# A change to a kernel

A Trainium2 kernel in Tile for eight cores. Each change is traced through the code before it is run; then its result is given, and at the end why.

## The inputs

From the reference program:

~~~python
D_MODEL = 1024
BATCH = 1
SEQ = 256
DEPTH = 2
MLA_HEADS = 6
MLA_NOPE = 64
MLA_ROPE = 32
MLA_V = 64
MLA_Q_RANK = 256
MLA_KV_RANK = 128
ATTN_Q_BLOCK = 128
RET_HEADS = 5
RET_DK = 64
RET_DV = 64
RET_CHUNK = 128
MOBA_HEADS = 5
MOBA_DH = 64
MOBA_BLOCK = 256
MOBA_TOPK = 3
MOBA_Q_CHUNK = 64
ROPE_THETA = 10000.0
LN_EPS = 1e-5
RMS_EPS = 1e-6
D_FF = 2816
N_EXPERTS = 8
TOP_K = 2
D_FF_EXPERT = 3584
DN_ALPHA = (2 * DEPTH) ** 0.25
DN_BETA = (8 * DEPTH) ** -0.25
W_MLA_OUT = MLA_HEADS * MLA_V
W_RET_OUT = RET_HEADS * RET_DV
W_MOBA_OUT = MOBA_HEADS * MOBA_DH
MIX_WIDTH = W_MLA_OUT + W_RET_OUT + W_MOBA_OUT
IN_SIZES = (MLA_Q_RANK, MLA_KV_RANK, MLA_ROPE,
            RET_HEADS * RET_DK, RET_HEADS * RET_DK, RET_HEADS * RET_DV, RET_HEADS * RET_DV,
            MOBA_HEADS * MOBA_DH, MOBA_HEADS * MOBA_DH, MOBA_HEADS * MOBA_DH)
D_IN = sum(IN_SIZES)
N_DENSE = (DEPTH + 1) // 2
N_MOE = DEPTH // 2
kernel_name = "hymba_mla_retnet_moba_deepnorm_moe"
~~~

The reference program's inputs, by name, type and shape, before any split over the cores:

~~~text
x: bfloat16 [1, 256, 1024]
ln_emb_g: bfloat16 [1024]
ln_emb_b: bfloat16 [1024]
w_in: bfloat16 [2, 1024, 2656]
q_norm_g: bfloat16 [2, 256]
kv_norm_g: bfloat16 [2, 128]
w_uq: bfloat16 [2, 256, 576]
w_ukv: bfloat16 [2, 128, 768]
beta_mla: bfloat16 [2, 384]
beta_moba: bfloat16 [2, 320]
w_o: bfloat16 [2, 1024, 1024]
ln1_g: bfloat16 [2, 1024]
ln1_b: bfloat16 [2, 1024]
ffn_w_gate: bfloat16 [1, 1024, 2816]
ffn_w_up: bfloat16 [1, 1024, 2816]
ffn_w_down: bfloat16 [1, 2816, 1024]
router: bfloat16 [1, 1024, 8]
exp_w_gate: bfloat16 [1, 8, 1024, 3584]
exp_w_up: bfloat16 [1, 8, 1024, 3584]
exp_w_down: bfloat16 [1, 8, 3584, 1024]
ln2_g: bfloat16 [2, 1024]
ln2_b: bfloat16 [2, 1024]
~~~

## The kernel

This version passes the check below. Parts that the changes do not touch are left out, as marked.

~~~python
import contextlib
import itertools
import math
import numpy as np
import ml_dtypes
import concourse.bass as bass
from concourse import mybir
BF = mybir.dt.bfloat16
F32 = mybir.dt.float32
HF = mybir.dt.float16
ET = mybir.EngineType
ACT = mybir.ActivationFunctionType
OP = mybir.AluOpType
AX = mybir.AxisListType
GR = [list(range(8))]
A8 = ("core_a", "core_b", "hbm")
ALPHA = 4.0 ** 0.25
NARM = 128
MISC = 16
def input_shard_spec():
    return {
        "ffn_w_gate": (None, None, A8),
        "ffn_w_up": (None, None, A8),
        "ffn_w_down": (None, A8, None),
        "exp_w_gate": (None, ("core_a", "core_b"), None, "hbm"),
        "exp_w_up": (None, ("core_a", "core_b"), None, "hbm"),
        "exp_w_down": (None, ("core_a", "core_b"), "hbm", None),
    }
def kinds_of(r):
    return [["mla"] * 2, ["mla"] * 2, ["mla"] * 2, ["ret"] * 2, ["ret"] * 2, ["ret"], ["moba"] * 3, ["moba"] * 2][r]
def head_ids(r):
    first = [0, 2, 4, 0, 2, 4, 0, 3][r]
    return [first + i for i in range(len(kinds_of(r)))]
def out_row(r):
    return [0, 128, 256, 384, 512, 640, 704, 896][r]
def rope_np(dim):
    pos = np.arange(256, dtype=np.float32)
    inv = (10000.0 ** (-np.arange(0, dim, 2, dtype=np.float32) / dim)).astype(np.float32)
    ang = pos[None, :] * inv[:, None]
    c, s = np.cos(ang), np.sin(ang)
    return np.concatenate([c, c], 0), np.concatenate([-s, s], 0)
def tables():
    f = np.zeros((8, 128, 512 + 1152 + MISC), np.float32)
    b = np.zeros((8, 128, 128), np.float32)
    p = np.arange(128)
    q0, k0 = p[:, None], np.arange(128)[None, :]
    q1, k1 = 128 + p[:, None], np.arange(256)[None, :]
    for r in range(8):
        kinds, ids = kinds_of(r), head_ids(r)
        c, s = np.ones((128, 256), np.float32), np.zeros((128, 256), np.float32)
        if kinds[0] == "mla":
            cc, ss = rope_np(32)
            c, s = np.tile(cc, (4, 1)), np.tile(ss, (4, 1))
            for m in range(128):
                i = m % 32
                b[r, i if m < 64 else (i + 16) % 32, m] = 1.0
        else:
            cc, ss = rope_np(64)
            for h in range(min(len(kinds), 2)):
                if kinds[h] == "ret":
                    c[64 * h:64 * h + 64], s[64 * h:64 * h + 64] = cc, ss
            for m in range(128):
                b[r, (m // 64) * 64 + (m % 64 + 32) % 64, m] = 1.0
        f[r, :, 0:256], f[r, :, 256:512] = c, s
        for h in range(len(kinds)):
            t = f[r, :, 512 + 384 * h:512 + 384 * h + 384]
            if kinds[h] == "ret":
                lg = math.log(1.0 - 2.0 ** (-5.0 - ids[h]))
                d = np.arange(256)[None, :] - p[:, None]
                t[:, 0:256] = np.where(d >= 0, np.exp(lg * np.maximum(d, 0)) * 0.125, 0.0)
                d = np.arange(128)[None, :] - p[:, None]
                t[:, 256:384] = np.where(d >= 0, np.exp(lg * np.maximum(d, 0)) * 0.125, 0.0)
            else:
                sl = 2.0 ** (-8.0 * (ids[h] + 1.0) / 5) if kinds[h] == "moba" else 0.0
                t[:, 0:128] = np.where(k0 <= q0, -8.0 * sl * (q0 - k0), -1e30)
                t[:, 128:384] = np.where(k1 <= q1, -8.0 * sl * (q1 - k1), -1e30)
        m = f[r, :, 1664:]
        m[:, 0], m[:, 1], m[:, 2], m[:, 3] = 1e-6, 1e-5, 96e-6, 1e-5 / (ALPHA * ALPHA)
        grp = np.array([0, 0, 0, 1, 1, 1, 2, 2])[p // 16]
        m[:, 4] = np.array([128.0 / 384, 0.0, 128.0 / 320])[grp]
        m[:, 5] = np.array([1e-6, 1.0, 1e-6])[grp]
    return f, b.astype(ml_dtypes.bfloat16)
def consts():
    p = np.arange(128)
    ident = np.eye(128, dtype=np.float32)
    ones = np.ones((128, 128), np.float32)
    grp = np.array([0, 0, 0, 1, 1, 1, 2, 2])[p // 16]
    gsum = np.where((p[:, None] % 16 == p[None, :] % 16) & (grp[:, None] == grp[None, :]) & (grp[:, None] != 1), 1.0, 0.0)
    triu = np.where(p[:, None] < p[None, :], 1.0, 0.0)
    iota1 = np.tile(np.arange(1, 257, dtype=np.float32), (128, 1))
    i32 = np.arange(32)
    summ = [np.where(((p[:, None] % 16) * 2 + b) == i32[None, :], 1.0, 0.0) for b in range(2)]
    c = np.concatenate([ident, ones, gsum, triu, iota1] + summ, 1).astype(np.float32)
    m4 = np.where((p[:, None] % 32) == (p[None, :] % 32), 0.25, 0.0).astype(np.float32)
    return c.astype(ml_dtypes.bfloat16), m4
def kernel(tc, ins, outs):
    nc = tc.nc
    out = outs[0]
    pid = nc.partition_id()
# ... lines 100 to 105 left out
    V, S, T, G = nc.vector, nc.scalar, nc.tensor, nc.gpsimd
    const = tc.sbuf_pool(name="const", bufs=1)
    big = tc.sbuf_pool(name="big", bufs=1)
    work = tc.sbuf_pool(name="work", bufs=1)
    psum = tc.psum_pool(name="psum", bufs=4)
    with const as const, big as big, work as work, psum as psum, tc.manual_schedule(engines={ET.SP}):
# ... lines 112 to 114 left out
        def bank():
            t = pools[next(turn) % len(pools)].tile([128, 512], F32, name="ps")
            return t
        early0 = tc.sbuf_pool(name="early0", bufs=1)
        early1 = tc.sbuf_pool(name="early1", bufs=1, side="right")
        e1 = early1.__enter__()
        tabf = e1.tile([128, 1664], F32, name="tabf")
        misc = const.tile([128, MISC], F32, name="misc")
        tabb = const.tile([128, 128], BF, name="tabb")
        cst = const.tile([128, 832], BF, name="cst")
        m4 = const.tile([128, 128], F32, name="m4")
        g4 = const.tile([128, 4, 256], BF, name="g4")
        b4 = const.tile([128, 4, 256], BF, name="b4")
        ident, ones, gsum, triu = (cst[:, 128 * i:128 * i + 128] for i in range(4))
        iota1 = cst[:, 512:768]
        summ = [cst[:, 768 + 32 * b:800 + 32 * b] for b in range(2)]
        C_, S_ = tabf[:, 0:256], tabf[:, 256:512]
        eps6, eps5, eps96, epsa, rsc, rbi = (misc[:, i:i + 1] for i in range(6))
        zero = const.tile([128, 1], F32, name="zero")
        V.memset(zero[:], 0.0)
        eps5c = const.tile([128, 1], F32, name="eps5c")
        V.memset(eps5c[:], 1e-5)
        S.preload_act_table(ACT.Sqrt)
        va = const.tile([16, 128], BF, name="va")
        vb = const.tile([128, 128], BF, name="vb")
        vecA = const.tile([128, 16], F32, name="vecA")
        vecs = const.tile([128, 128], F32, name="vecs")
        G.memset(vb[:], 1.0)
        wg_e = big.tile([128, 2, 8, 1792], BF, name="wg_e")
        wu_e = big.tile([128, 2, 8, 1792], BF, name="wu_e")
        xb = [work.tile([128, 2056], HF, name=f"xT{i}") for i in range(2)]
        xT = [t[:, 0:2048].rearrange("p (k t) -> p k t", k=8) for t in xb]
        land = [t[:].rearrange("p (b f) -> p b f", b=2) for t in xb]
        part = work.tile([128, 2, 1028], HF, name="part")
        V.memset(part[:, :, 1024:1028], 0.0)
        wrt = const.tile([128, 8, 10], BF, name="wrt")
        eps_ = [early0.__enter__(), e1]
        ep = eps_[0]
        xem = tc.sbuf_pool(name="xem", bufs=1, side="right")
        xin = xem.__enter__().tile([128, 2, 1024], BF, name="xin")
        win = [eps_[l].tile([128, 8, 576], BF, name=f"win{l}") for l in range(2)]
        wor = [eps_[l].tile([128, 2, 1024], BF, name=f"wor{l}") for l in range(2)]
        wuq = [eps_[l].tile([128, 2, 192], BF, name=f"wuq{l}") for l in range(2)]
        wukv = [eps_[l].tile([128, 256], BF, name=f"wukv{l}") for l in range(2)]
        fg = ep.tile([128, 8, 352], BF, name="fg")
        fu = ep.tile([128, 8, 352], BF, name="fu")
        fd = ep.tile([128, 3, 1024], BF, name="fd")
        def gated(dst, src, after, eng=nc.sync):
            d = eng.dma_start(out=dst, in_=src)
            if after is not None:
                tc.add_manual_dep(d.ins, after.ins.name, mybir.DependencyInfo(mybir.DependencyClass.Sync, mybir.DependencyReason.DATA), reason="paced load")
        def pin(inst, after):
            tc.add_manual_dep(inst.ins, after.ins.name, mybir.DependencyInfo(mybir.DependencyClass.NoSync, mybir.DependencyReason.SCHED_ONLY), reason="order")
            return inst
# ... lines 169 to 175 left out
        G.dma_start(out=vb[96:100, :], in_=ins["q_norm_g"].rearrange("l (k f) -> (l k) f", f=128))
        G.dma_start(out=vb[100:102, :], in_=ins["kv_norm_g"][:, :])
        G.dma_start(out=vb[80:86, :], in_=ins["beta_mla"].rearrange("l (k f) -> (l k) f", f=128))
        G.dma_start(out=vb[64:66, :], in_=ins["beta_moba"][:, 0:128])
        G.dma_start(out=vb[66:68, 0:64], in_=ins["beta_moba"][:, 128:192])
        G.dma_start(out=vb[68:70, :], in_=ins["beta_moba"][:, 192:320])
        tf = tabf_d[bass.ds(pid, 1), :, :]
        G.dma_start(out=tabf[:, 0:512], in_=tf[:, :, 0:512].rearrange("o p f -> (o p) f"))
        G.dma_start(out=misc[:], in_=tf[:, :, 1664:1664 + MISC].rearrange("o p f -> (o p) f"))
        G.dma_start(out=tabb[:], in_=tabb_d[bass.ds(pid, 1), :, :].rearrange("o p f -> (o p) f"))
        def load_win(l):
            w = ins["w_in"][l].rearrange("(k p) c -> p k c", p=128)
            for arm in tc.SwitchCoreId([ET.SP], n=NARM):
                r = arm.logical % 8
                kinds, ids = kinds_of(r), head_ids(r)
                if kinds[0] == "mla":
                    nc.sync.dma_start(out=win[l][:, :, 0:416], in_=w[:, :, 0:416])
                    nc.sync.dma_start(out=wuq[l][:], in_=ins["w_uq"][l, :, 192 * r:192 * r + 192].rearrange("(k p) c -> p k c", p=128))
                    nc.sync.dma_start(out=wukv[l][:], in_=ins["w_ukv"][l, :, 256 * r:256 * r + 256])
                else:
                    w1 = 64 * len(ids)
                    base = (416 if kinds[0] == "ret" else 1696) + 64 * ids[0]
                    for c in range(4 if kinds[0] == "ret" else 3):
                        nc.sync.dma_start(out=win[l][:, :, w1 * c:w1 * c + w1], in_=w[:, :, base + 320 * c:base + 320 * c + w1])
                r0, nr = out_row(r), 64 * len(ids)
                nc.sync.dma_start(out=wor[l][0:min(nr, 128), 0, :], in_=ins["w_o"][l, r0:r0 + min(nr, 128), :])
                if nr > 128:
                    nc.sync.dma_start(out=wor[l][0:64, 1, :], in_=ins["w_o"][l, r0 + 128:r0 + 192, :])
        load_win(0)
        uq = [eps_[l].tile([128, 2, 256], BF, name=f"uq{l}") for l in range(2)]
        def prep_uq(l):
            for kt in range(2):
                src = wuq[l][:, kt, :].rearrange("p (h c) -> p h c", h=2)
                G.tensor_copy(uq[l][:, kt, 0:128].rearrange("p (h c) -> p h c", h=2), src[:, :, 0:64])
                G.tensor_copy(uq[l][:, kt, 128:192].rearrange("p (h c) -> p h c", h=2), src[:, :, 64:96])
                sw = uq[l][:, kt, 192:256].rearrange("p (h c) -> p h c", h=2)
                G.tensor_copy(sw[:, :, 0:16], src[:, :, 80:96])
                G.tensor_copy(sw[:, :, 16:32], src[:, :, 64:80])
        prep_uq(0)
        def load_ffn(after):
            gated(fg[:], ins["ffn_w_gate"][0].rearrange("(k p) c -> p k c", p=128), after)
            gated(fu[:], ins["ffn_w_up"][0].rearrange("(k p) c -> p k c", p=128), after)
            gated(fd[:, 0:2, :], ins["ffn_w_down"][0, 0:256, :].rearrange("(k p) c -> p k c", p=128), after)
            gated(fd[0:96, 2, :], ins["ffn_w_down"][0, 256:352, :], after)
        def load_late(after):
            for i, (gn, bn) in enumerate((("ln1_g", "ln1_b"), ("ln2_g", "ln2_b"))):
                for c in range(4):
                    for dst, nme in ((g4, gn), (b4, bn)):
                        gated(dst[32 * c:32 * c + 32, i::2, :], ins[nme][:, 256 * c:256 * c + 256].unsqueeze(0).broadcast_to([32, 2, 256]), after, G)
            gated(m4[:], m4_d[:, :], after, G)
            gated(wrt[:, :, 0:2], ins["router"][0, :, bass.ds((pid // 2) * 2, 2)].rearrange("(k p) e -> p k e", p=128), after, G)
            gated(wrt[:, :, 2:10], ins["router"][0].rearrange("(k p) e -> p k e", p=128), after, G)
        wd = {}
        def bulk_chunks():
            for e in range(2):
                for c in range(7):
                    sl = slice(256 * c, 256 * c + 256)
                    yield wg_e[:, e, :, sl], ins["exp_w_gate"][0, e, :, sl].rearrange("(k p) c -> p k c", p=128)
                    yield wu_e[:, e, :, sl], ins["exp_w_up"][0, e, :, sl].rearrange("(k p) c -> p k c", p=128)
                for c in range(7):
                    yield wd[e][:, 2 * c:2 * c + 2, :], ins["exp_w_down"][0, e, 256 * c:256 * c + 256, :].rearrange("(k p) c -> p k c", p=128)
        todo = list(range(42))
        chunks = bulk_chunks()
        def release(n, after=None):
            for dst, src in itertools.islice(chunks, n):
                todo.pop()
                gated(dst, src, after)
        def warm(src, n, after=None, w=256):
            pw = bank()
            for i in range(n):
                m = T.matmul(pw[:, 0:w], src[:, 0:128], src[:, 0:w], start=True, stop=True)
                if i == 0 and after is not None:
                    pin(m, after)
        with tc.sbuf_pool(name="emb", bufs=1, side="right") as em:
# ... lines 250 to 253 left out
            xn = em.tile([128, 2, 1024], HF, name="xn")
            for a in range(2):
                st = em.tile([128, 2, 6], F32, name=f"st{a}")
                mv = em.tile([128, 2], F32, name=f"mv{a}")
                rs = em.tile([128, 1], F32, name=f"rs{a}")
# ... lines 259 to 267 left out
            for kt in range(8):
# ... lines 269 to 273 left out
                if kt % 2:
                    S.activation(xT[0][:, kt, :], src, ACT.Identity, bias=vecA[:, 8 + kt:9 + kt], scale=vecA[:, kt:kt + 1])
                else:
                    V.tensor_scalar(xT[0][:, kt, :], src, vecA[:, kt:kt + 1], vecA[:, 8 + kt:9 + kt], OP.mult, OP.add)
        xem.__exit__(None, None, None)
        pv = bank()
        T.matmul(pv[:, 0:128], vb[:], ident, start=True, stop=True)
        i0 = V.tensor_copy(vecs[:], pv[:, 0:128])
        load_late(i0)
        load_ffn(i0)
        release(4, i0)
        def allgather(dst, src):
            with tc.collective(replica_groups=GR, shared_outs=[dst[:]], sems=1) as cc:
                n = cc.remote_dma_broadcast_einops(dst[:], src[:], remote_sem=cc.sems[0], repeat="R p f -> S p R f")
                cc.wait_inc(cc.sems[0], n, acquire=[dst[:]])
        def attention(l, x, ap):
            W = win[l]
            kvt = ap.tile([128, 2, 128], HF, name="kvt")
            q = ap.tile([128, 2, 256], HF, name="q")
            k = ap.tile([128, 2, 256], HF, name="k")
            qr = ap.tile([128, 256], HF, name="qr")
            kr = ap.tile([128, 256], HF, name="kr")
            tB = ap.tile([128, 256], F32, name="tB")
            cq = ap.tile([128, 2, 256], HF, name="cq")
            ckv = ap.tile([128, 256], HF, name="ckv")
            sq = ap.tile([128, 3, 256], BF, name="sq")
            rt = ap.tile([128, 4], F32, name="rt")
            v = ap.tile([128, 2, 192], HF, name="v")
            z = ap.tile([128, 3, 384], F32, name="z")
            P = ap.tile([128, 3, 384], HF, name="P")
            PT = ap.tile([128, 3, 384], HF, name="PT")
            nm = ap.tile([128, 3, 2], F32, name="nm")
            sm = ap.tile([128, 3, 2], F32, name="sm")
# ... lines 307 to 309 left out
            bs = ap.tile([128, 4, 6], F32, name="bs")
            ba = ap.tile([128, 2, 2, 2], F32, name="ba")
            rg = ap.tile([128, 2, 2], F32, name="rg")
            oT = ap.tile([128, 2, 256], HF, name="oT")
            def proj(ps, c0, c1):
                for kt in range(8):
                    T.matmul(ps, W[:, kt, c0:c1], x[:, kt, :], start=kt == 0, stop=kt == 7)
            def rope_rows(dst, n, plain, swapped):
                V.tensor_tensor(tA[0:n, :], plain, C_[0:n, :], OP.mult)
                V.tensor_tensor(tB[0:n, :], swapped, S_[0:n, :], OP.mult)
                V.tensor_tensor(dst, tA[0:n, :], tB[0:n, :], OP.add)
            for arm in tc.SwitchCoreId([ET.PE, ET.DVE, ET.Activation], n=NARM):
# ... lines 322 to 329 left out
                if mla:
# ... lines 331 to 334 left out
                    proj(pkv[:, 0:256], 256, 384)
                    V.tensor_scalar(ckv[:], pkv[:, 0:256], gk, None, OP.mult)
                    S.activation(sq[:, 2, :], pkv[:, 0:256], ACT.Square, bias=zero[:])
                    pkr = bank()
                    proj(pkr[0:32, 0:256], 384, 416)
                    S.copy(k[0:32, 1, :], pkr[0:32, 0:256])
                    prt = bank()
                    for b in range(2):
                        T.matmul(prt[:, 2 + b:3 + b], sq[:, 2, 128 * b:128 * b + 128], ones[:, 0:1], start=True, stop=True)
                    S.activation(rt[:, 2:4], prt[:, 2:4], ACT.Sqrt, bias=eps6, scale=1.0 / 128)
                    V.reciprocal(rt[:, 2:4], rt[:, 2:4])
                    pvv = bank()
                    for b in range(2):
                        T.matmul(pvv[:, 256 * b:256 * b + 256], ckv[:, 128 * b:128 * b + 128], ukv, start=True, stop=True)
                    for b in range(2):
                        V.tensor_scalar(kvt[:, b, :], pvv[:, 256 * b:256 * b + 128], rt[:, 2 + b:3 + b], None, OP.mult)
                        S.activation(v[:, b, 0:128], pvv[:, 256 * b + 128:256 * b + 256], ACT.Copy, scale=rt[:, 2 + b:3 + b])
                    pks = bank()
                    T.matmul(pks[:, 0:256], tabb[0:32, :], k[0:32, 1, :], start=True, stop=True)
                    rope_rows(kr[0:64, :], 64, pks[0:64, 0:256], pks[64:128, 0:256])
                    for j in range(2):
                        pq = bank()
                        proj(pq[:, 0:256], 128 * j, 128 * j + 128)
                        V.tensor_scalar(cq[:, j, :], pq[:, 0:256], qg[:, j:j + 1], None, OP.mult)
                        S.activation(sq[:, j, :], pq[:, 0:256], ACT.Square, bias=zero[:])
                    pkn = bank()
                    for b in range(2):
                        T.matmul(pkn[:, 128 * b:128 * b + 128], kvt[:, b, :], ident, start=True, stop=True)
                    S.copy(k[:, 0, :], pkn[:, 0:256])
                    for b in range(2):
                        for kt in range(2):
                            T.matmul(prt[:, b:b + 1], sq[:, kt, 128 * b:128 * b + 128], ones[:, 0:1], start=kt == 0, stop=kt == 1)
                    a0 = S.activation(rt[:, 0:2], prt[:, 0:2], ACT.Sqrt, bias=eps96, scale=96.0 / 256)
                    pin(S.preload_act_table(ACT.Exp), a0)
                    V.reciprocal(rt[:, 0:2], rt[:, 0:2])
                    V.tensor_scalar(rt[:, 0:2], rt[:, 0:2], -1.0, None, OP.mult)
                    pqn = bank()
                    pqp = bank()
                    for kt in range(2):
                        T.matmul(pqp[:, 0:256], uq[l][:, kt, 128:256], cq[:, kt, :], start=kt == 0, stop=kt == 1)
                    for kt in range(2):
                        T.matmul(pqn[:, 0:256], uq[l][:, kt, 0:128], cq[:, kt, :], start=kt == 0, stop=kt == 1)
                    rope_rows(qr[0:64, :], 64, pqp[0:64, 0:256], pqp[64:128, 0:256])
                    S.copy(q[:, 0, :], pqn[:, 0:256])
                else:
                    ng = wt if kind == "ret" else 0
                    for i in range(2 if nh == 3 else 1):
                        n = 64 if i else w0
                        pk = bank()
                        proj(pk[0:n, 0:256], wt + 128 * i, wt + 128 * i + n)
                        V.tensor_copy(k[0:n, i, :], pk[0:n, 0:256])
                        pq = bank()
                        proj(pq[0:n, 0:256], 128 * i, 128 * i + n)
                        S.copy(q[0:n, i, :], pq[0:n, 0:256])
                    if ng:
                        for (a_, d_) in ((k, kr), (q, qr)):
                            psw = bank()
                            T.matmul(psw[0:w0, 0:256], tabb[0:w0, 0:w0], a_[0:w0, 0, :], start=True, stop=True)
                            rope_rows(d_[0:w0, :], w0, a_[0:w0, 0, :], psw[0:w0, 0:256])
                    n = wt + ng
                    for b in range(2):
                        pvv = bank()
                        for kt in range(8):
                            T.matmul(pvv[:, 0:n], x[:, kt, 128 * b:128 * b + 128], W[:, kt, 2 * wt:2 * wt + n], start=kt == 0, stop=kt == 7)
                        S.copy(v[:, b, 0:wt], pvv[:, 0:wt])
                        if ng:
                            a0 = S.activation(gs[:, b, 0:ng], pvv[:, wt:n], ACT.Silu, bias=zero[:])
                    if ng:
                        pin(S.preload_act_table(ACT.Sqrt), a0)
                if kind == "ret":
                    po = bank()
                    for h in range(nh):
# ... lines 407 to 415 left out
                        for b in range(2):
                            V.bn_stats(bs[:, 2 * h + b, :], po[:, 128 * h + 64 * b:128 * h + 64 * b + 64])
                            V.bn_aggr(ba[:, h, b, :], bs[:, 2 * h + b, :])
                    S.activation(rg[:, 0:nh, :], ba[:, 0:nh, :, 1], ACT.Sqrt, bias=eps6)
                    V.reciprocal(rg[:, 0:nh, :], rg[:, 0:nh, :])
                    for h in range(nh):
                        hs = slice(64 * h, 64 * h + 64)
                        for b in range(2):
                            V.tensor_scalar(on[:, b, hs], po[:, 128 * h + 64 * b:128 * h + 64 * b + 64], ba[:, h, b, 0:1], rg[:, h, b:b + 1], OP.subtract, OP.mult)
                    V.tensor_tensor(ob[:, :, 0:wt], on[:, :, 0:wt], gs[:, :, 0:wt], OP.mult)
                    pot = bank()
                    for b in range(2):
                        T.matmul(pot[0:wt, 128 * b:128 * b + 128], ob[:, b, 0:wt], ident, start=True, stop=True)
                    S.copy(oT[0:wt, 0, :], pot[0:wt, 0:256])
                    V.memset(part[:, :, 1024:1026], 0.0)
                else:
                    pss = []
                    for h in range(nh):
                        hs = slice(64 * (h % 2), 64 * (h % 2) + 64)
                        ps = bank()
                        pss.append(ps)
                        for b, (c0, c1) in enumerate(((0, 128), (128, 384))):
                            nk = c1 - c0
                            i0 = T.matmul(ps[:, c0:c1], q[hs, h // 2, 128 * b:128 * b + 128], k[hs, h // 2, 0:nk], start=True, stop=not mla)
                            if mla:
                                i0 = T.matmul(ps[:, c0:c1], qr[32 * h:32 * h + 32, 128 * b:128 * b + 128], kr[32 * h:32 * h + 32, 0:nk], start=False, stop=True)
                    warm(cst, 6, i0, 512)
                    for h in range(nh):
                        tab = tabf[:, 512 + 384 * h:896 + 384 * h]
                        for b, (c0, c1) in enumerate(((0, 128), (128, 384))):
                            V.tensor_tensor_reduce(z[:, h, c0:c1], pss[h][:, c0:c1], tab[:, c0:c1], rt[:, b:b + 1] if mla else -0.125, 3e38, OP.add, OP.min, nm[:, h, b:b + 1])
                            S.activation(P[:, h, c0:c1], z[:, h, c0:c1], ACT.Exp, bias=nm[:, h, b:b + 1], scale=-1.0, accum_out=sm[:, h, b:b + 1])
                    pot = bank()
                    pot2 = bank() if nh == 3 else None
                    for h in range(nh):
                        V.reciprocal(sm[:, h, :], sm[:, h, :])
                        for b, (c0, c1) in enumerate(((0, 128), (128, 384))):
                            V.tensor_scalar(P[:, h, c0:c1], P[:, h, c0:c1], sm[:, h, b:b + 1], None, OP.mult)
                        pp = bank()
                        for c in range(3):
                            T.matmul(pp[:, 128 * c:128 * c + 128], P[:, h, 128 * c:128 * c + 128], ident, start=True, stop=True)
                        (S.copy if h % 2 else V.tensor_copy)(PT[:, h, :], pp[:, 0:384])
                        vs = slice(64 * h, 64 * h + 64)
                        po_ = pot2[0:64, :] if h == 2 else pot[64 * h:64 * h + 64, :]
                        T.matmul(po_[:, 0:128], v[:, 0, vs], PT[:, h, 0:128], start=True, stop=True)
                        T.matmul(po_[:, 128:256], v[:, 0, vs], PT[:, h, 128:256], start=True, stop=False)
                        T.matmul(po_[:, 128:256], v[:, 1, vs], PT[:, h, 256:384], start=False, stop=True)
                    bcol = 80 + 3 * l + r if mla else (64 if r == 6 else 68) + l
                    V.tensor_scalar(oT[:, 0, :], pot[:, 0:256], vecs[:, bcol:bcol + 1], None, OP.mult)
                    a0 = S.activation(sq[:, 0, :], pot[:, 0:256], ACT.Square, bias=zero[:])
                    if nh == 3:
                        V.tensor_scalar(oT[0:64, 1, :], pot2[0:64, 0:256], vecs[0:64, bcol + 2:bcol + 3], None, OP.mult)
                        a0 = S.activation(sq[0:64, 1, :], pot2[0:64, 0:256], ACT.Square, bias=zero[0:64, :])
                if kind != "ret":
                    pin(S.preload_act_table(ACT.Sqrt), a0)
                for b in range(2):
                    for hf in range(2):
                        pd = bank()
                        T.matmul(pd[:], oT[0:w0, 0, b::2], wor[l][0:w0, 0, 512 * hf:512 * hf + 512], start=True, stop=nh < 3)
                        if nh == 3:
                            T.matmul(pd[:], oT[0:64, 1, b::2], wor[l][0:64, 1, 512 * hf:512 * hf + 512], start=False, stop=True)
                        if hf:
                            S.activation(part[:, b, 512 * hf:512 * hf + 512], pd[:], ACT.Copy, scale=1.0 / ALPHA)
                        else:
                            V.tensor_scalar(part[:, b, 512 * hf:512 * hf + 512], pd[:], 1.0 / ALPHA, None, OP.mult)
                if kind != "ret":
                    pz = bank()
                    for b in range(2):
                        T.matmul(pz[:, b:b + 1], sq[0:w0, 0, b::2], ones[0:w0, 0:1], start=True, stop=nh < 3)
                        if nh == 3:
                            T.matmul(pz[:, b:b + 1], sq[0:64, 1, b::2], ones[0:64, 0:1], start=False, stop=True)
                    V.tensor_scalar(nm[:, 0, :], pz[:, 0:2], 1.0 / 128, None, OP.mult)
                    V.tensor_copy(part[:, :, 1024], nm[:, 0, :])
                    V.tensor_tensor(part[:, :, 1025], nm[:, 0, :], part[:, :, 1024], OP.subtract)
        def ffn_hidden(x, wg, wu, widths, hT, gate, ap):
            c = 0
            for i, n in enumerate(widths):
                pg, pu = bank(), bank()
                for kt in range(8):
                    T.matmul(pg[0:n, 0:256], wg(kt, c, n), x[:, kt, :], start=kt == 0, stop=kt == 7)
                for kt in range(8):
                    T.matmul(pu[0:n, 0:256], wu(kt, c, n), x[:, kt, :], start=kt == 0, stop=kt == 7)
                s = ap.tile([128, 256], F32, name=f"fs{i % 2}")
                S.activation(s[0:n, :], pg[0:n, 0:256], ACT.Silu, bias=zero[0:n, :])
                if gate is not None:
                    V.tensor_tensor(s[0:n, :], s[0:n, :], gate, OP.mult)
                V.tensor_tensor(hT(i)[0:n, :], s[0:n, :], pu[0:n, 0:256], OP.mult)
                c += n
        def ffn_down(terms):
            for b in range(2):
                for h in range(2):
                    pd = bank()
                    for i, (hh, w) in enumerate(terms):
                        T.matmul(pd[:], hh(b), w(h), start=i == 0, stop=i == len(terms) - 1)
                    if h:
                        S.activation(part[:, b, 512 * h:512 * h + 512], pd[:], ACT.Copy, scale=1.0 / ALPHA)
                    else:
                        V.tensor_scalar(part[:, b, 512 * h:512 * h + 512], pd[:], 1.0 / ALPHA, None, OP.mult)
        def reduce_ln(li, x, gat, res, ap, scaled, n=0):
            yp = bank()
            xo = ap.tile([128, 8, 32], HF, name="xown")
            V.tensor_copy(xo[:], x[:, :, bass.ds(pid * 32, 32)])
            for c in range(4):
                for k in range(2):
                    i0 = T.matmul(yp[32 * c:32 * c + 32, 128 * k:128 * k + 128], xo[:, 2 * c + k, :], ident, start=k == 0, stop=False, skip_group_check=True)
            warm(cst, 10, i0)
            wd_ = 1028 if scaled else 1024
            with tc.collective(replica_groups=GR, shared_outs=[gat], sems=1) as cc:
                cnt = cc.remote_dma_broadcast_einops(gat[:, :, 0:wd_], part[:, :, 0:wd_], remote_sem=cc.sems[0], rearrange="R (S p) b f -> S (R p) b f")
                cc.wait_inc(cc.sems[0], cnt, acquire=[gat])
            lhs = summ
            if scaled:
                pz = bank()
                sc = ap.tile([128, 2], F32, name="rsc")
                sm_ = ap.tile([128, 2, 32], HF, name="rsm")
                i0 = T.matmul(pz[:, 0:2], gsum, gat[:, :, 1024], start=True, stop=False)
                release(n, i0)
                T.matmul(pz[:, 0:2], gsum, gat[:, :, 1025], start=False, stop=True)
                S.activation(sc[:], pz[:, 0:2], ACT.Sqrt, bias=rbi, scale=rsc)
                V.reciprocal(sc[:], sc[:])
                for b in range(2):
                    V.tensor_scalar(sm_[:, b, :], summ[b], sc[:, b:b + 1], None, OP.mult)
                lhs = [sm_[:, b, :] for b in range(2)]
            for c in range(4):
                for b in range(2):
                    i0 = T.matmul(yp[32 * c:32 * c + 32, 0:256], lhs[b], gat[:, b, 256 * c:256 * c + 256], start=False, stop=b == 1, skip_group_check=True)
                    if c == 0 and b == 0 and not scaled:
                        release(n, i0)
            st = ap.tile([128, 6], F32, name="rst")
            mv = ap.tile([128, 2], F32, name="rmv")
            m2 = ap.tile([128, 2], F32, name="rm2")
            t = ap.tile([128, 256], F32, name="rt_")
            V.bn_stats(st[:], yp[:, 0:256])
            V.bn_aggr(mv[:], st[:])
            V.scalar_tensor_tensor(mv[:, 1:2], mv[:, 0:1], mv[:, 0:1], mv[:, 1:2], OP.mult, OP.add)
            pm = bank()
            i0 = T.matmul(pm[:, 0:2], m4[:], mv[:], start=True, stop=True)
            warm(cst, 7, i0)
            V.tensor_copy(m2[:], pm[:, 0:2])
            V.scalar_tensor_tensor(mv[:, 1:2], m2[:, 0:1], m2[:, 0:1], m2[:, 1:2], OP.mult, OP.subtract)
            S.activation(mv[:, 1:2], mv[:, 1:2], ACT.Sqrt, bias=epsa, scale=-1.0)
            V.scalar_tensor_tensor(t[:], yp[:, 0:256], m2[:, 0:1], g4[:, li, :], OP.subtract, OP.mult)
            V.reciprocal(mv[:, 1:2], mv[:, 1:2])
            V.scalar_tensor_tensor(res[:], t[:], mv[:, 1:2], b4[:, li, :], OP.mult, OP.add)
        def share(res, xo, ap):
            xsh = ap.tile([128, 8, 32], HF, name="xsh")
            pt = bank()
            for k in range(2):
                i0 = T.matmul(pt[:, 128 * k:128 * k + 128], res[:, 128 * k:128 * k + 128], ident, start=True, stop=True)
            warm(cst, 18, i0)
            V.tensor_copy(xsh[:].rearrange("p (c k) t -> p k c t", k=2), pt[:, 0:256].rearrange("p (k c t) -> p k c t", k=2, c=4))
            xd = xo.rearrange("p k (r t) -> p k r t", r=8)
            with tc.collective(replica_groups=GR, shared_outs=[xo], sems=1) as cc:
                cnt = cc.remote_dma_broadcast_einops(xd, xsh[:], remote_sem=cc.sems[0], repeat="R p k t -> S p k R t")
                cc.wait_inc(cc.sems[0], cnt, acquire=[xo])
        def arrived(x):
            pf = bank()
            return T.matmul(pf[0:1, 0:1], x[:, 0, 0:1], ones[:, 0:1], start=True, stop=True)
        def mixer(l, x, xo, n):
            with tc.sbuf_pool(name=f"at{l}", bufs=1, side="right") as ap:
                attention(l, x, ap)
                res = ap.tile([128, 256], HF, name="res")
                reduce_ln(2 * l, x, land[1], res, ap, True, n)
                share(res, xo, ap)
        mixer(0, xT[0], xT[1], 3)
        x0 = arrived(xT[1])
        release(4, x0)
        load_win(1)
        with tc.sbuf_pool(name="ff", bufs=1, side="right") as ap:
            h = ap.tile([128, 3, 256], BF, name="h")
            ffn_hidden(xT[1], lambda kt, c, n: fg[:, kt, c:c + n], lambda kt, c, n: fu[:, kt, c:c + n], [128, 128, 96], lambda i: h[:, i, :], None, ap)
            ns = [128, 128, 96]
            ffn_down([(lambda b, i=i: h[0:ns[i], i, b::2], lambda hf, i=i: fd[0:ns[i], i, 512 * hf:512 * hf + 512]) for i in range(3)])
            res = ap.tile([128, 256], HF, name="res")
            reduce_ln(1, xT[1], land[0], res, ap, False, 3)
            share(res, xT[0], ap)
        x0 = arrived(xT[0])
        prep_uq(1)
        early0.__exit__(None, None, None)
        mid = tc.sbuf_pool(name="mid", bufs=1)
        wd_e0 = mid.__enter__().tile([128, 14, 1024], BF, name="wd_e0")
        wd[0] = wd_e0
        release(10, x0)
        mixer(1, xT[0], xT[1], 3)
        x0 = arrived(xT[1])
        early1.__exit__(None, None, None)
        extra_cm.__exit__(None, None, None)
        pools.pop()
        x = xT[1]
        wd[1] = wg_e[:, 0, :, :].rearrange("p k c -> p (k c)").rearrange("p (a b) -> p a b", a=14)
        with tc.psum_pool(name="gup", bufs=1) as gup, tc.sbuf_pool(name="moe", bufs=1, side="right") as mp:
            gu = [gup.tile([128, 512], F32, name=f"gu{i}") for i in range(4)]
            for g in gu:
                V.memset(g[:], 0.0)
            xtok = xT[0].rearrange("p a b -> p (a b)").rearrange("p (b f) -> p b f", b=2)
            lg = mp.tile([128, 2, 10], F32, name="lg")
            m8 = mp.tile([128, 2, 8], F32, name="m8")
            mk = mp.tile([128, 2, 2], BF, name="mk")
            hs = mp.tile([128, 2, 1], F32, name="hs")
            gd = mp.tile([128, 2, 2], F32, name="gd")
            pm = mp.tile([128, 2, 2], F32, name="pm")
            ci = mp.tile([128, 2], mybir.dt.int32, name="ci")
            sel = mp.tile([128, 2, 2, 256], BF, name="sel")
            selg = mp.tile([128, 2, 256], HF, name="selg")
            selT = mp.tile([128, 2, 2, 256], HF, name="selT")
            xe = [mp.tile([128, 8, 256], BF, name=f"xe{j}") for j in range(2)]
            hb = [mp.tile([128, 14, 256], BF, name=f"hb{j}") for j in range(2)]
            yT = mp.tile([128, 8, 256], HF, name="yT")
            ys = [mp.tile([128, 2, 1024], HF, name=f"ys{j}") for j in range(2)]
# ... lines 625 to 662 left out
            def dyn(ap_, eng, j):
                return ap_.shape_from_register(regs[eng, j])
            def gather(j):
                for kt in range(8):
                    if kt % 2 == 0:
                        pg = bank()
                    reg = pg[:, 256 * (kt % 2):256 * (kt % 2) + 256]
                    for b in range(2):
                        T.matmul(dyn(reg, T, j), xtok[:, b, 128 * kt:128 * kt + 128], dyn(sel[:, b, j, :], T, j), start=b == 0, stop=b == 1)
                    if kt % 2:
                        S.activation(dyn(xe[j][:, kt, :], S, j), dyn(reg, S, j), ACT.Copy)
                    else:
                        V.tensor_copy(dyn(xe[j][:, kt, :], V, j), dyn(reg, V, j))
            def gate_up(j):
                for i in range(14):
                    g = gu[i % 4]
                    for (w, c0) in ((wg_e, 0), (wu_e, 256)):
                        for kt in range(8):
                            T.matmul(dyn(g[:, c0:c0 + 256], T, j), w[:, j, kt, 128 * i:128 * i + 128], dyn(xe[j][:, kt, :], T, j), start=kt == 0, stop=kt == 7)
                    s = mp.tile([128, 256], F32, name=f"es{i % 2}")
                    S.activation(s[:], g[:, 0:256], ACT.Silu, bias=zero[:])
                    V.tensor_tensor(hb[j][:, i, :], s[:], g[:, 256:512], OP.mult)
# ... lines 685 to 701 left out
            def sel_t():
                for j in range(2):
                    pt = bank()
                    for b in range(2):
                        V.tensor_scalar(selg[:, b, :], sel[:, b, j, :], gd[:, b, j:j + 1], 0.5, OP.mult, OP.mult)
                        for sb in range(2):
                            T.matmul(pt[:, 256 * sb + 128 * b:256 * sb + 128 * b + 128], selg[:, b, 128 * sb:128 * sb + 128], ident, start=True, stop=True)
                    V.tensor_copy(selT[:, j, :, :], pt[:].rearrange("p (s t) -> p s t", s=2))
# ... lines 710 to 718 left out
            res = mp.tile([128, 256], BF, name="resf")
# ... lines 720 to 727 left out
~~~

## The check

Each version is built for the chip and then run in the instruction-level simulator with its race detector on. The run must end, and the outputs must be finite and agree with the reference within bounds. A version can fail by a data race, a semaphore race, a deadlock, NaN or inf, wrong values, a read of memory that it has not written, or a refusal by the build. The simulator fills memory that was never written with NaN and refuses most reads of bytes that still belong to an earlier tile. Tile gives a tile its slot at its first write; tiles of one tag take their slots in the order in which the code first writes them, while other ready work may be reordered; a deadlock over slots is found when the kernel is built.

## Change 1, to the kernel above

~~~diff
--- before.py
+++ after.py
@@ -50,7 +50,7 @@
         c, s = np.ones((128, 256), np.float32), np.zeros((128, 256), np.float32)
         if kinds[0] == "mla":
             cc, ss = rope_np(32)
-            c, s = np.tile(cc, (4, 1)), np.tile(ss, (4, 1))
+            c = np.concatenate([np.tile(cc, (2, 1)), np.tile(ss, (2, 1))])
             for m in range(128):
                 i = m % 32
                 b[r, i if m < 64 else (i + 16) % 32, m] = 1.0
@@ -90,7 +90,8 @@
     iota1 = np.tile(np.arange(1, 257, dtype=np.float32), (128, 1))
     i32 = np.arange(32)
     summ = [np.where(((p[:, None] % 16) * 2 + b) == i32[None, :], 1.0, 0.0) for b in range(2)]
-    c = np.concatenate([ident, ones, gsum, triu, iota1] + summ, 1).astype(np.float32)
+    both = np.where(p[:, None] % 64 == p[None, :] % 64, 1.0, 0.0)
+    c = np.concatenate([ident, ones, gsum, triu, iota1] + summ + [both], 1).astype(np.float32)
     m4 = np.where((p[:, None] % 32) == (p[None, :] % 32), 0.25, 0.0).astype(np.float32)
     return c.astype(ml_dtypes.bfloat16), m4
 def kernel(tc, ins, outs):
@@ -121,12 +122,13 @@
         tabf = e1.tile([128, 1664], F32, name="tabf")
         misc = const.tile([128, MISC], F32, name="misc")
         tabb = const.tile([128, 128], BF, name="tabb")
-        cst = const.tile([128, 832], BF, name="cst")
+        cst = const.tile([128, 960], BF, name="cst")
         m4 = const.tile([128, 128], F32, name="m4")
         g4 = const.tile([128, 4, 256], BF, name="g4")
         b4 = const.tile([128, 4, 256], BF, name="b4")
         ident, ones, gsum, triu = (cst[:, 128 * i:128 * i + 128] for i in range(4))
         iota1 = cst[:, 512:768]
+        both = cst[:, 832:960]
         summ = [cst[:, 768 + 32 * b:800 + 32 * b] for b in range(2)]
         C_, S_ = tabf[:, 0:256], tabf[:, 256:512]
         eps6, eps5, eps96, epsa, rsc, rbi = (misc[:, i:i + 1] for i in range(6))
@@ -203,10 +205,12 @@
                     nc.sync.dma_start(out=wor[l][0:64, 1, :], in_=ins["w_o"][l, r0 + 128:r0 + 192, :])
         load_win(0)
         uq = [eps_[l].tile([128, 2, 256], BF, name=f"uq{l}") for l in range(2)]
-        def prep_uq(l):
+        def prep_uq(l, after=None):
             for kt in range(2):
                 src = wuq[l][:, kt, :].rearrange("p (h c) -> p h c", h=2)
-                G.tensor_copy(uq[l][:, kt, 0:128].rearrange("p (h c) -> p h c", h=2), src[:, :, 0:64])
+                i0 = G.tensor_copy(uq[l][:, kt, 0:128].rearrange("p (h c) -> p h c", h=2), src[:, :, 0:64])
+                if after is not None:
+                    tc.add_manual_dep(i0.ins, after.ins.name, mybir.DependencyInfo(mybir.DependencyClass.Sync, mybir.DependencyReason.DATA), reason="late prep")
                 G.tensor_copy(uq[l][:, kt, 128:192].rearrange("p (h c) -> p h c", h=2), src[:, :, 64:96])
                 sw = uq[l][:, kt, 192:256].rearrange("p (h c) -> p h c", h=2)
                 G.tensor_copy(sw[:, :, 0:16], src[:, :, 80:96])
@@ -294,6 +298,7 @@
             qr = ap.tile([128, 256], HF, name="qr")
             kr = ap.tile([128, 256], HF, name="kr")
             tB = ap.tile([128, 256], F32, name="tB")
+            kp = ap.tile([128, 256], HF, name="kp")
             cq = ap.tile([128, 2, 256], HF, name="cq")
             ckv = ap.tile([128, 256], HF, name="ckv")
             sq = ap.tile([128, 3, 256], BF, name="sq")
@@ -351,7 +356,10 @@
                         S.activation(v[:, b, 0:128], pvv[:, 256 * b + 128:256 * b + 256], ACT.Copy, scale=rt[:, 2 + b:3 + b])
                     pks = bank()
                     T.matmul(pks[:, 0:256], tabb[0:32, :], k[0:32, 1, :], start=True, stop=True)
-                    rope_rows(kr[0:64, :], 64, pks[0:64, 0:256], pks[64:128, 0:256])
+                    V.tensor_tensor(kp[:], pks[:, 0:256], C_, OP.mult)
+                    pkx = bank()
+                    T.matmul(pkx[:, 0:256], both, kp[:], start=True, stop=True)
+                    S.copy(kr[:], pkx[:, 0:256])
                     for j in range(2):
                         pq = bank()
                         proj(pq[:, 0:256], 128 * j, 128 * j + 128)
@@ -374,7 +382,7 @@
                         T.matmul(pqp[:, 0:256], uq[l][:, kt, 128:256], cq[:, kt, :], start=kt == 0, stop=kt == 1)
                     for kt in range(2):
                         T.matmul(pqn[:, 0:256], uq[l][:, kt, 0:128], cq[:, kt, :], start=kt == 0, stop=kt == 1)
-                    rope_rows(qr[0:64, :], 64, pqp[0:64, 0:256], pqp[64:128, 0:256])
+                    V.tensor_tensor(qr[:], pqp[:, 0:256], C_, OP.mult)
                     S.copy(q[:, 0, :], pqn[:, 0:256])
                 else:
                     ng = wt if kind == "ret" else 0
@@ -438,8 +446,9 @@
                             nk = c1 - c0
                             i0 = T.matmul(ps[:, c0:c1], q[hs, h // 2, 128 * b:128 * b + 128], k[hs, h // 2, 0:nk], start=True, stop=not mla)
                             if mla:
-                                i0 = T.matmul(ps[:, c0:c1], qr[32 * h:32 * h + 32, 128 * b:128 * b + 128], kr[32 * h:32 * h + 32, 0:nk], start=False, stop=True)
-                    warm(cst, 6, i0, 512)
+                                for g in (32 * h, 64 + 32 * h):
+                                    i0 = T.matmul(ps[:, c0:c1], qr[g:g + 32, 128 * b:128 * b + 128], kr[g:g + 32, 0:nk], start=False, stop=g >= 64)
+                    warm(cst, 2, i0, 512)
                     for h in range(nh):
                         tab = tabf[:, 512 + 384 * h:896 + 384 * h]
                         for b, (c0, c1) in enumerate(((0, 128), (128, 384))):
@@ -466,8 +475,6 @@
                     if nh == 3:
                         V.tensor_scalar(oT[0:64, 1, :], pot2[0:64, 0:256], vecs[0:64, bcol + 2:bcol + 3], None, OP.mult)
                         a0 = S.activation(sq[0:64, 1, :], pot2[0:64, 0:256], ACT.Square, bias=zero[0:64, :])
-                if kind != "ret":
-                    pin(S.preload_act_table(ACT.Sqrt), a0)
                 for b in range(2):
                     for hf in range(2):
                         pd = bank()
@@ -475,18 +482,20 @@
                         if nh == 3:
                             T.matmul(pd[:], oT[0:64, 1, b::2], wor[l][0:64, 1, 512 * hf:512 * hf + 512], start=False, stop=True)
                         if hf:
-                            S.activation(part[:, b, 512 * hf:512 * hf + 512], pd[:], ACT.Copy, scale=1.0 / ALPHA)
+                            a0 = S.activation(part[:, b, 512 * hf:512 * hf + 512], pd[:], ACT.Copy, scale=1.0 / ALPHA)
                         else:
                             V.tensor_scalar(part[:, b, 512 * hf:512 * hf + 512], pd[:], 1.0 / ALPHA, None, OP.mult)
+                    if b == 0 and kind != "ret":
+                        pz = bank()
+                        for bb in range(2):
+                            T.matmul(pz[:, bb:bb + 1], sq[0:w0, 0, bb::2], ones[0:w0, 0:1], start=True, stop=nh < 3)
+                            if nh == 3:
+                                T.matmul(pz[:, bb:bb + 1], sq[0:64, 1, bb::2], ones[0:64, 0:1], start=False, stop=True)
+                        V.tensor_scalar(nm[:, 0, :], pz[:, 0:2], 1.0 / 128, None, OP.mult)
+                        V.tensor_copy(part[:, :, 1024], nm[:, 0, :])
+                        V.tensor_tensor(part[:, :, 1025], nm[:, 0, :], part[:, :, 1024], OP.subtract)
                 if kind != "ret":
-                    pz = bank()
-                    for b in range(2):
-                        T.matmul(pz[:, b:b + 1], sq[0:w0, 0, b::2], ones[0:w0, 0:1], start=True, stop=nh < 3)
-                        if nh == 3:
-                            T.matmul(pz[:, b:b + 1], sq[0:64, 1, b::2], ones[0:64, 0:1], start=False, stop=True)
-                    V.tensor_scalar(nm[:, 0, :], pz[:, 0:2], 1.0 / 128, None, OP.mult)
-                    V.tensor_copy(part[:, :, 1024], nm[:, 0, :])
-                    V.tensor_tensor(part[:, :, 1025], nm[:, 0, :], part[:, :, 1024], OP.subtract)
+                    pin(S.preload_act_table(ACT.Sqrt), a0)
         def ffn_hidden(x, wg, wu, widths, hT, gate, ap):
             c = 0
             for i, n in enumerate(widths):
@@ -563,7 +572,7 @@
             for k in range(2):
                 i0 = T.matmul(pt[:, 128 * k:128 * k + 128], res[:, 128 * k:128 * k + 128], ident, start=True, stop=True)
             warm(cst, 18, i0)
-            V.tensor_copy(xsh[:].rearrange("p (c k) t -> p k c t", k=2), pt[:, 0:256].rearrange("p (k c t) -> p k c t", k=2, c=4))
+            i0 = V.tensor_copy(xsh[:].rearrange("p (c k) t -> p k c t", k=2), pt[:, 0:256].rearrange("p (k c t) -> p k c t", k=2, c=4))
             xd = xo.rearrange("p k (r t) -> p k r t", r=8)
             with tc.collective(replica_groups=GR, shared_outs=[xo], sems=1) as cc:
                 cnt = cc.remote_dma_broadcast_einops(xd, xsh[:], remote_sem=cc.sems[0], repeat="R p k t -> S p k R t")
@@ -588,9 +597,9 @@
             ffn_down([(lambda b, i=i: h[0:ns[i], i, b::2], lambda hf, i=i: fd[0:ns[i], i, 512 * hf:512 * hf + 512]) for i in range(3)])
             res = ap.tile([128, 256], HF, name="res")
             reduce_ln(1, xT[1], land[0], res, ap, False, 3)
-            share(res, xT[0], ap)
+            i0 = share(res, xT[0], ap)
         x0 = arrived(xT[0])
-        prep_uq(1)
+        prep_uq(1, x0)
         early0.__exit__(None, None, None)
         mid = tc.sbuf_pool(name="mid", bufs=1)
         wd_e0 = mid.__enter__().tile([128, 14, 1024], BF, name="wd_e0")
~~~

### Trace

1. The diff, hunk by hunk.
- `tables()`: for MLA, `c` becomes 64 cosine rows over 64 sine rows; `s` stays zero.
- `consts()` and `cst`: 128 columns are added (832 to 960), and `both = cst[:, 832:960]`.
- `prep_uq`: an optional Sync edge on the first GpSimd copy of each `kt`.
- `kp`: a new fp16 tile `[128, 256]`.
- K rope: one product, a matmul with `both` into new bank `pkx`, and a copy to all 128 rows of `kr`.
- Q rope: one product into `qr[:]`.
- Scores: the one 32-row rope matmul becomes two, at `32*h` and `64+32*h`; `warm` goes from 6 to 2.
- Sqrt preload moves after the output projection; `pz` and the statistics columns of `part` move between the two `b` trips.
- `share`: `i0` is bound, and the call site binds its result.
- `prep_uq(1, x0)`.

2. Table shapes. `rope_np(32)` gives two 32x256 arrays. Two tiled copies of each give 64 rows, and concatenation gives 128x256, which fits `f[r, :, 0:256]`. `S_` is now zero on MLA cores, but both MLA calls of `rope_rows` are gone. The remaining caller is under `if ng:`, on retention cores. No reader is left with a zero table.

3. Rope algebra for K. `tabb[0:32, :]` yields rows 0-63 as two plain copies and rows 64-127 as two swapped copies. `kp` is therefore k·cos on rows 0-63 and swapped·sin on 64-127. `both` gives `kr[m] = kp[m%64] + kp[m%64+64]`, the rotated key on every 32-row group. For Q, `uq` columns 128:256 are plain h0, plain h1, swapped h0, swapped h1. At h=0 the groups are 0 and 64; at h=1 they are 32 and 96. Their dot products sum to (q·cos + swapped·sin)·kr. The value is right if both products accumulate.

4. Are the new operands written and legal? `kp` is written whole by VectorE with one PSUM input and one SBUF input. `both` is bf16 against fp16 `kp`, the same pairing as `ident` with fp16 `PT` inputs. `qr` and `kr` are written on all 128 rows before rows 64-127 are read. The DMA line for `cst` is left out. No unwritten row appears in the printed code.

5. Is there space? Padding each tile to 32 bytes per partition: const 8160, big 114688, work 12384, early0 33024 and e1 22272 total 190528. The printed `at0` tiles, `kp` included, take 19456, and `res` with the `reduce_ln` and `share` tiles adds 2816. The sum is 212800, against about 208 KiB. Lines 307-309, where `tA`, `gs`, `on` and `ob` probably stand, are left out. Before the change fewer than 1000 bytes were free for them, so a separate 1024-byte `tA` was already impossible and views are likely. The printed total only just fits; a refusal remains a side risk.

6. Does `pkx` upset the PSUM slots? From `prt` the order is `prt, pvv, pks, pkx, pq, pq, pkn`, then `pqn, pqp`. `psum` has 4 slots; the full pool list is left out. If two pools alternate, `prt`, `pks`, first `pq` and `pkn` share one, exactly four. The next one there, `pqp`, is written after the last `prt` read by Sqrt has been issued. The readers of `pks` and `pq` do not depend on later tiles. No slot cycle is visible.

7. Does the late `prep_uq` cycle? `x0` is the matmul of `arrived(xT[0])`, which depends on the FFN's share and not on `uq[1]`. GpSimd waits for it, then fills `uq[1]`, read later by `mixer(1)`. The other copies carry no edge but only read loaded `wuq[1]`. `share` returns None, and `i0` there is never used.

8. Moved statistics. `sq` is complete before `pz`; `nm[:, 0, :]` is overwritten after the Exp readers under tracked dependencies. Columns 1024 and 1025 of `part` are still written before the broadcast. `a0` is now always the last Copy activation on non-retention arms, since `hf=1` runs at both `b`. Moving the preload changes table timing only; these lines yield no fault.

9. Rope score matmuls by hand. For h=0, b=0 into `ps[:, 0:128]`: q rows 0-63 with `start=True`; `qr[0:32]` with `start=False`; `qr[64:96]` with `start=False, stop=True`. For b=1 the same three go to `ps[:, 128:384]`. For h=1 they are rows 64-127, then 32-63, then 96-127. All destinations of one head lie in the one bank of `ps`, on all four output quadrants.

10. Can the last two of each group run together? Each has K=32 and M=128, so both use 32-row tiles of one tiling mode, at row positions 0 and 64 (h=0) or 32 and 96 (h=1). The Trainium skill's PSUM page says different row tiles may not access one PSUM bank at the same time and that software must synchronize them; two such writes of one mode into the same bank and quadrant were measured to raise `PSUM_COLLISION`. The TensorE page says matmuls in distinct row groups run concurrently, with starts about 4 ns apart. In-order starts and completions therefore do not separate the streaming of 128 or 256 columns.

11. Does anything between them order them? `for g in (32 * h, 64 + 32 * h)` issues them back to back, with no other engine's instruction between. Tile gives two TensorE instructions queue order only, which is not enough across row tiles. Reading the same `qr` and `kr` adds no wait between them. The following `warm` is K=128 into another bank, after the pair.

12. Was this present before? The earlier code had one 32-row rope matmul per region. At h=1 it followed a 64-row matmul at 64-127, a different tiling mode, and that version passes. Across heads the banks differ: `ps = bank()` per h. The pair of same-mode 32-row tiles in one bank is new, once per b on both heads of each MLA core. Two matmuls accumulating at the same addresses overlap with no ordering.

13. Weighing. The algebra, writers, semaphore edges and tables close. The space total is tight but the printed part fits. The unordered same-bank row tiles are met at the first MLA attention, in every MLA arm, and come first. Uncertainty remains over how strictly the simulator models row-tile concurrency; without that model the values would be right. The forecast is a PSUM bank conflict between the `g = 32*h` and `g = 64+32*h` matmuls.

Verdict before the run: it fails with a data race (chance of passing: 45 in 100).

### Result

The version failed with a data race.

~~~text
concourse.bass_interp.WorkerRaceCondition: Worker process crashed during simulation: 1 (exit code 1), 2 (exit code 1), 3 (exit code 1)
Worker 1 raised bass_rust.PsumBankConflict: PSUM bank conflict (core 0): PE WRITE(ps_1419) and the earlier PE WRITE(ps_1419) both use PSUM bank 6, partitions 0-31, and nothing orders them: the earlier instruction is PE instruction #168 and engine PE is only synchronized with PE instructions through #158. PSUM collision: two Tensor Engine matmuls from different row tiles (stationary operands at SBUF partitions 0 and 64, tiling mode 32x128) write the same PSUM bank quadrant (partitions 0-127 and 0-127) without ordering. The PE array runs different row tiles of one tiling mode concurrently; on tr [cut]
Prior Instruction I-1421 :  PE Matmult out=[dt.float32@ps_1419_set:[[512, 128], [1, 128]]] in=[dt.float16@kr_879_set:[[256, 32], [1, 128]], dt.float16@qr_878_set:[[256, 32], [1, 128]]] start_tensor_calc=False stop_tensor_calc=False tile_size=(32, 128) tile_position=(0, 0) ldweights=False  layer=timed_kernel
Current Instruction I-1422 :  PE Matmult out=[dt.float32@ps_1419_set:[[512, 128], [1, 128]]] in=[dt.float16@kr_879_set+16384:[[256, 32], [1, 128]], dt.float16@qr_878_set+16384:[[256, 32], [1, 128]]] start_tensor_calc=False stop_tensor_calc=True tile_size=(32, 128) tile_position=(64, 0) ldweights=False  update:S[PE_88]+=3 layer=timed_kernel
Prior Instruction Traceback:
File "kernel.py", line 589, in kernel
mixer(0, xT[0], xT[1], 3)
File "kernel.py", line 585, in mixer
attention(l, x, ap)
File "kernel.py", line 450, in attention
i0 = T.matmul(ps[:, c0:c1], qr[g:g + 32, 128 * b:128 * b + 128], kr[g:g + 32, 0:nk], start=False, stop=g >= 64)
~~~

## Trying a fix

Steps 10 and 11 found this. I-1421 (`kr_879_set`, position (0, 0)) and I-1422 (`+16384`, position (64, 0)) are `g = 0` and `g = 64` at `h = 0`, both 32x128, writing `ps_1419` in bank 6. One 64-row contraction per head must replace each pair.

~~~diff
--- before.py
+++ after.py
@@ -51,8 +51,8 @@
         if kinds[0] == "mla":
             cc, ss = rope_np(32)
-            c = np.concatenate([np.tile(cc, (2, 1)), np.tile(ss, (2, 1))])
+            c = np.tile(np.concatenate([cc, ss]), (2, 1))
             for m in range(128):
                 i = m % 32
-                b[r, i if m < 64 else (i + 16) % 32, m] = 1.0
+                b[r, i if m % 64 < 32 else (i + 16) % 32, m] = 1.0
         else:
             cc, ss = rope_np(64)
@@ -91,5 +91,5 @@
     i32 = np.arange(32)
     summ = [np.where(((p[:, None] % 16) * 2 + b) == i32[None, :], 1.0, 0.0) for b in range(2)]
-    both = np.where(p[:, None] % 64 == p[None, :] % 64, 1.0, 0.0)
+    both = np.where((p[:, None] // 64 == p[None, :] // 64) & (p[:, None] % 32 == p[None, :] % 32), 1.0, 0.0)
     c = np.concatenate([ident, ones, gsum, triu, iota1] + summ + [both], 1).astype(np.float32)
     m4 = np.where((p[:, None] % 32) == (p[None, :] % 32), 0.25, 0.0).astype(np.float32)
@@ -212,8 +212,8 @@
                 if after is not None:
                     tc.add_manual_dep(i0.ins, after.ins.name, mybir.DependencyInfo(mybir.DependencyClass.Sync, mybir.DependencyReason.DATA), reason="late prep")
-                G.tensor_copy(uq[l][:, kt, 128:192].rearrange("p (h c) -> p h c", h=2), src[:, :, 64:96])
-                sw = uq[l][:, kt, 192:256].rearrange("p (h c) -> p h c", h=2)
-                G.tensor_copy(sw[:, :, 0:16], src[:, :, 80:96])
-                G.tensor_copy(sw[:, :, 16:32], src[:, :, 64:80])
+                sw = uq[l][:, kt, 128:256].rearrange("p (h c) -> p h c", h=2)
+                G.tensor_copy(sw[:, :, 0:32], src[:, :, 64:96])
+                G.tensor_copy(sw[:, :, 32:48], src[:, :, 80:96])
+                G.tensor_copy(sw[:, :, 48:64], src[:, :, 64:80])
         prep_uq(0)
         def load_ffn(after):
@@ -447,6 +447,5 @@
                             i0 = T.matmul(ps[:, c0:c1], q[hs, h // 2, 128 * b:128 * b + 128], k[hs, h // 2, 0:nk], start=True, stop=not mla)
                             if mla:
-                                for g in (32 * h, 64 + 32 * h):
-                                    i0 = T.matmul(ps[:, c0:c1], qr[g:g + 32, 128 * b:128 * b + 128], kr[g:g + 32, 0:nk], start=False, stop=g >= 64)
+                                i0 = T.matmul(ps[:, c0:c1], qr[hs, 128 * b:128 * b + 128], kr[hs, 0:nk], start=False, stop=True)
                     warm(cst, 2, i0, 512)
                     for h in range(nh):
~~~

Each head's plain and swapped rows now stand together at `64*h`, so the rope matmul uses the same row tile as the `q` matmul before it, and queue order suffices. Tables, `tabb`, `both` and `uq` follow one layout: cosine, sine, cosine, sine. No tile or bank is added. A wrong row order would give wrong values, and the late `prep_uq` and moved statistics have not run yet; both traced clean. Chance of passing: 88 in 100.

The patched version passed the check.

The pass confirms that one 64-row rope matmul per region, in the row tile of the `q` matmul before it, satisfies the check; the patched version was not run on a chip. This cures the fault and keeps the single product in each rope. "One 64-row contraction per head must replace each pair" is too strict: ordering the 32-row matmuls that share a bank, within each pair and from the pair of one `b` to that of the next, would also do. The late `prep_uq` and moved statistics were not tested alone.

## Why change 1 failed

The rule comes from the message and a skill page: two matmuls from different row tiles of one tiling mode must not write one PSUM bank quadrant without ordering, and queue order does not supply it.

The earlier kernel had one 32-row rope matmul per region beside a 64-row one, a different tiling mode, and both regions of a bank used the same start rows.

A run on a chip is exposed too: the Trainium skill's PSUM page reports error 1004 for such writes at four or more fp32 columns per matmul.

The trace in hindsight. Steps 10 to 12 decided it. The build reached simulation, so the doubt of step 5 about a refusal is settled, as is the doubt of step 13 about how the simulator models row tiles. Steps 5 and 6 leaned on left-out lines: the views for `tA` and the pool list. The pass of the patched version agrees with steps 7 and 8, which found no fault in the late `prep_uq` and the moved statistics.

To carry over. When a contraction is split into several small-K matmuls that write one PSUM bank quadrant, compare the tiling modes and the start partitions of their stationary operands. Different row tiles of one tiling mode need an ordering that queue order does not supply, or separate banks, or a layout that puts the rows into one row tile.
